# Two-layer trunk: window pooling, differential attention, gated linear attention, squared-ReLU MLP

A Trainium2 kernel in Tile, and a series of changes to it. Each change is traced through the code, then its result is given.

Each of two layers splits scaled activations into high and low float32r parts and projects them on the PE into PSUM. It then runs gated linear attention in 64-token chunks, a 16-unit differential attention loop over four heads, and window pooling. Projection jobs sit in the queue `todo` and are issued in slices by `fill`, whose budgets place them between the attention matmuls. Inside this phase the PE order is the order of the code (`tc.manual_schedule`), while the other engines follow tracked dependencies and the free slots of each tag. The branches write `yh` and `yl`, `output` contracts them into `h`, and a squared-ReLU MLP follows. The last layer ends in a norm that is stored by DMA.

## The inputs

The reference program's inputs, by name, type and shape:

~~~text
x: float32 [1, 512, 1024]
norm1_g: float32 [2, 1024]
w_in: float32 [2, 1024, 2576]
pool_w: float32 [2, 4, 64, 64]
pool_scale: float32 [2, 256]
diff_lq1: float32 [2, 64]
diff_lk1: float32 [2, 64]
diff_lq2: float32 [2, 64]
diff_lk2: float32 [2, 64]
diff_norm_g: float32 [2, 512]
gla_w_gate2: float32 [2, 16, 128]
gla_b_gate: float32 [2, 128]
gla_norm_g: float32 [2, 256]
w_out: float32 [2, 1024, 1024]
norm2_g: float32 [2, 1024]
w_mlp1: float32 [2, 1024, 4096]
w_mlp2: float32 [2, 4096, 1024]
final_norm_g: float32 [1024]
~~~

## The kernel

This version passes the check below.

~~~python
import math
from contextlib import ExitStack
import concourse.bass as bass
import concourse.tile as tile
from concourse import mybir
from concourse._compat import with_exitstack
F32 = mybir.dt.float32
F32R = mybir.dt.float32r
I32 = mybir.dt.int32
AF = mybir.ActivationFunctionType
ALU = mybir.AluOpType
AX = mybir.AxisListType
PSUM = bass.MemoryType.PSUM
P = 128
L = 2
D = 1024
T = 512
KT = D // P
NT = T // P
DFF = 4096
FT = DFF // P
EPS = 1e-6
CHUNK = 64
NCH = T // CHUNK
DH = 4
GH = 4
GK = 32
GV = 64
HALF = 2
W = 16 + T
BIG = 1.0e30
LEAD = [(0, 0), (1, 0), (2, 0), (3, 0), (0, 1), (1, 1), (2, 1), (3, 1)] + [(k, m) for k in range(4, KT) for m in range(2)]
GF = (1.3, 1.3, 3.3, 6.5, 2.0, 1.6, 3.0, 0.7, 5.0, 1.0)
SF = (3.5, 3.5, 3.6, 3.6, 3.6, 4.2, 4.2, 4.2, 4.2, 4.2, 3.5, 3.5, 3.5, 3.0, 3.0, 3.0)
C_G1 = 0
C_G2 = C_G1 + L * KT
C_GF = C_G2 + L * KT
C_PS = C_GF + KT
C_DG = C_PS + L * 2
C_GG = C_DG + L * DH
C_LQ = C_GG + L * 2
C_END = C_LQ + L * 4 * 64
K_ID = 0
K_TRI = K_ID + P
K_HM = K_TRI + P
K_PF = K_HM + 256
K_IW = K_PF + 32
K_END = K_IW + 2
@with_exitstack
def trunk(ctx: ExitStack, tc: tile.TileContext, xt, wfm, wdv, wgv, wout, wm1, wm2, poolw, wg2, par, con, msk, out):
    nc = tc.nc
    nc.scalar.preload_act_table_set("natural_log_exp_and_others")
    cst = ctx.enter_context(tc.tile_pool(name="cst", bufs=1))
    res = ctx.enter_context(tc.tile_pool(name="res", bufs=1))
    wp = ctx.enter_context(tc.tile_pool(name="wp", bufs=3))
    sm = ctx.enter_context(tc.tile_pool(name="sm", bufs=2))
    pm = ctx.enter_context(tc.tile_pool(name="pm", bufs=2, space=PSUM))
    pc = ctx.enter_context(tc.tile_pool(name="pc", bufs=2, space=PSUM))
    pt_ = ctx.enter_context(tc.tile_pool(name="pt", bufs=1, space=PSUM))
    po_ = ctx.enter_context(tc.tile_pool(name="po", bufs=1, space=PSUM))
    def load(src, n=1024):
        raw = wp.tile([P, 1024], F32, name="raw", bufs=2)[:, 0:n]
        nc.sync.dma_start(out=raw, in_=src)
        return raw
    h = [res.tile([P, T], F32, name=f"h{k}") for k in range(KT)]
    pr = cst.tile([P, C_LQ], F32, name="pr")
    nc.scalar.dma_start(out=pr, in_=par[:, 0:C_LQ])
    first = []
    for k in range(KT):
        if k in (0, 3):
            first.append(load(wfm[0, k // 3]))
        nc.sync.dma_start(out=h[k], in_=xt[k])
    cn = cst.tile([P, K_END], F32, name="cn")
    nc.sync.dma_start(out=cn, in_=con)
    mk = cst.tile([P, P], I32, name="mk")
    nc.sync.dma_start(out=mk, in_=msk)
    ident = cn[:, K_ID:K_ID + P]
    tri = cn[:, K_TRI:K_TRI + P]
    hm = cn[:, K_HM:K_HM + 256]
    ones = cst.tile([P, P], F32, name="ones")
    nc.vector.memset(ones, 1.0)
    onesd = cst.tile([P, 1], F32, name="onesd")
    nc.vector.memset(onesd, 1.0 / D)
    mhalf = cst.tile([P, 16], F32, name="mhalf")
    nc.vector.memset(mhalf, -0.5)
    ke = cst.tile([P, NT, 2, P], F32, name="ke")
    atm = [cst.tile([P, GH, P], F32, name=f"atm{t}") for t in range(2)]
    ggs = cst.tile([P, NT, 17], F32, name="ggs")
    for z in (ke, *atm):
        nc.gpsimd.memset(z, 0.0)
    nc.gpsimd.memset(ggs, 1.0)
    def split(dst_h, dst_l, src, scale=None):
        if scale is None:
            nc.scalar.copy(out=dst_h, in_=src)
            nc.vector.tensor_sub(dst_l, src, dst_h.bitcast(F32))
        else:
            nc.scalar.activation(dst_h, src, AF.Copy, scale=scale)
            nc.vector.scalar_tensor_tensor(out=dst_l, in0=src, scalar=scale, in1=dst_h.bitcast(F32),
                                           op0=ALU.mult, op1=ALU.subtract)
    def cut(raw):
        n = raw.shape[1]
        wh = wp.tile([P, 1024], F32R, name="wh")[:, 0:n]
        wl = wp.tile([P, 1024], F32R, name="wl")[:, 0:n]
        split(wh, wl, raw)
        return wh, wl
    def weights(src, n=1024):
        return cut(load(src, n))
    def mm3(ps, sh, sl, mh, ml, first, last):
        nc.tensor.matmul(ps, sh, mh, start=first, stop=False)
        nc.tensor.matmul(ps, sh, ml, start=False, stop=False)
        nc.tensor.matmul(ps, sl, mh, start=False, stop=last)
    def square_acc(acc, src, first):
        if first:
            nc.scalar.activation(acc, src, AF.Square)
        else:
            sq = sm.tile([P, T], F32, name="sq")
            nc.scalar.activation(sq, src, AF.Square)
            nc.vector.tensor_add(acc, acc, sq)
    def token_norm(acc, squared):
        pt = pt_.tile([P, T], F32, name="pst", tag="pt")
        for t in range(NT):
            nc.tensor.matmul(pt[:, t:t + 1], acc[:, t * P:(t + 1) * P], onesd, start=True, stop=True)
        return diag(pt, NT, squared)
    def diag(pt, n, squared):
        ms = sm.tile([P, NT], F32, name="ms")[:, 0:n]
        nc.vector.tensor_scalar(out=ms, in0=pt[:, 0:n], scalar1=EPS, scalar2=None, op0=ALU.add)
        rt = sm.tile([P, NT], F32, name="rt")[:, 0:n]
        if squared:
            nc.vector.reciprocal(out=rt, in_=ms)
        else:
            nc.gpsimd.tensor_tensor(out=rt, in0=ms, in1=mhalf[:, 0:n], op=ALU.pow)
        dg = sm.tile([P, NT, P], F32, name="dg", tag="sq")[:, 0:n]
        nc.vector.tensor_tensor(out=dg, in0=ident.unsqueeze(1).broadcast_to([P, n, P]),
                                in1=rt.unsqueeze(2).broadcast_to([P, n, P]), op=ALU.mult)
        return rt, dg
    def across(dg, pool=sm, tag="rb"):
        n = dg.shape[1] * P
        pb = po_.tile([P, T], F32, name="psb", tag="po")[:, 0:n]
        nc.tensor.matmul(pb, ones, dg.rearrange("p a b -> p (a b)"), start=True, stop=True)
        rb = pool.tile([P, n], F32, name="rb", tag=tag, bufs=1)
        nc.scalar.copy(out=rb, in_=pb)
        return rb
    lam_init = [0.8 - 0.6 * math.exp(-0.3 * l) for l in range(L)]
    lamn = cst.tile([P, L], F32, name="lamn")
    gd = cst.tile([P, L, DH], F32, name="gd")
    def finish(op, acc, n, last):
        w = T // 2
        sq = sm.tile([P, T], F32, name="sq")[:, 0:w]
        nc.scalar.activation(sq, last, AF.Square)
        pt = pt_.tile([P, T], F32, name="pst", tag="pt")
        for t in range(2):
            nc.tensor.matmul(pt[:, t:t + 1], acc[:, n][:, t * P:(t + 1) * P], onesd, start=True, stop=False)
            nc.tensor.matmul(pt[:, t:t + 1], sq[:, t * P:(t + 1) * P], onesd, start=False, stop=True)
        rb = across(diag(pt, 2, False)[1], op, f"rb{n.start}")
        for k in range(KT):
            o = op.tile([P, w], F32, name="o", bufs=12)
            nc.vector.scalar_tensor_tensor(out=o, in0=h[k][:, n], scalar=pr[:, C_GF + k:C_GF + k + 1], in1=rb,
                                           op0=ALU.mult, op1=ALU.mult)
            (nc.sync, nc.scalar)[k % 2].dma_start(out=out[k][:, n], in_=o)
    for l in range(L):
        g1 = [pr[:, C_G1 + l * KT + k:C_G1 + l * KT + k + 1] for k in range(KT)]
        g2 = [pr[:, C_G2 + l * KT + k:C_G2 + l * KT + k + 1] for k in range(KT)]
        uh = [res.tile([P, T], F32R, name="uh", tag=f"uh{k}") for k in range(KT)]
        ul = [res.tile([P, T], F32R, name="ul", tag=f"ul{k}") for k in range(KT)]
        lead = []
        for k in range(KT):
            split(uh[k], ul[k], h[k], g1[k])
            if l == 0 and k in (0, 3):
                lead.append(cut(first[k // 3]))
        if l == 0:
            acc = sm.tile([P, T], F32, name="acc", bufs=1)
            for k in range(KT):
                square_acc(acc, h[k], k == 0)
        with ExitStack() as ph:
            at = ph.enter_context(tc.tile_pool(name=f"at{l}", bufs=1))
            a2 = ph.enter_context(tc.tile_pool(name=f"a2{l}", bufs=2))
            yh = [at.tile([P, T], F32R, name=f"yh{k}") for k in range(KT)]
            yl = [at.tile([P, T], F32R, name=f"yl{k}") for k in range(KT)]
            def tmp(name):
                return a2.tile([P, W], F32, name=name, tag="w", bufs=4)[:, 0:T]
            def pair(name, tag, dt=F32):
                return at.tile([P, 2, T], dt, name=name, tag=tag)
            live, todo, done, held = [], [], set(), {"p8", "p10"}
            def advance():
                n = sum(len(j["src"]) for j in live)
                for j in todo:
                    if j["w"] is None:
                        n += len(j["src"])
                        if n > 3:
                            break
                        j["w"] = [weights(x, x.shape[1]) for x in j["src"]]
                        live.append(j)
            def run(j):
                yield from j["body"](j["w"])
                live.remove(j)
            current = [None]
            def fill(us, upto=None):
                if upto in done:
                    return
                while us > 0 or upto:
                    if current[0] is None:
                        if not todo or todo[0]["name"] in held:
                            assert not upto
                            return
                        advance()
                        j = todo.pop(0)
                        current[0] = (j["name"], run(j))
                    name, gen = current[0]
                    try:
                        us -= next(gen)
                    except StopIteration:
                        current[0] = None
                        done.add(name)
                        if name == upto:
                            return
            def add(name, src, body):
                todo.append(dict(name=name, src=src, body=body, w=None))
            def project(m, store):
                def body(w):
                    wh, wl = w[0]
                    ps = pm.tile([P, T], F32, name="psm", tag="pm")
                    for k in range(KT):
                        s = slice(k * P, (k + 1) * P)
                        mm3(ps, wh[:, s], wl[:, s], uh[k], ul[k], k == 0, k == KT - 1)
                        yield 0.65
                    store(ps)
                add(f"p{m}", [wfm[l, m]], body)
            def bytoken(name, srcs, nk, width, store):
                def body(w):
                    for t in range(NT):
                        ts = slice(t * P, (t + 1) * P)
                        ps = pm.tile([P, T], F32, name="psm", tag="pm")[:, 0:width]
                        for k in range(KT):
                            wh, wl = w[k // nk]
                            s = slice((k % nk) * width, (k % nk + 1) * width)
                            nc.tensor.matmul(ps, uh[k][:, ts], wh[:, s], start=k == 0, stop=False)
                            nc.tensor.matmul(ps, uh[k][:, ts], wl[:, s], start=False, stop=False)
                            nc.tensor.matmul(ps, ul[k][:, ts], wh[:, s], start=False, stop=k == KT - 1)
                            yield 0.34
                        store(t, ps)
                add(name, srcs, body)
            order = ph.enter_context(tc.manual_schedule(engines={mybir.EngineType.PE}))
            edqd = pair("edqd", "A1")
            ed, qd = edqd[:, 0], edqd[:, 1]
            kikd = pair("kikd", "A2")
            ki, kd = kikd[:, 0], kikd[:, 1]
            qbd = [a2.tile([P, 2, GH, P], F32, name="qbd", tag="pp", bufs=4) for _ in range(2)]
            for z in qbd:
                nc.gpsimd.memset(z, 0.0)
            gv = at.tile([P, NT, 256], F32, name="gv")
            w2 = at.tile([17, P], F32, name="w2")
            eg = pair("eg", "eg")
            norm = {}
            def store_gv(t, ps):
                rt = norm["rt"]
                nc.scalar.activation(gv[:, t], ps[:, :256], AF.Copy, scale=rt[:, t:t + 1])
                nc.scalar.activation(ggs[:, t, 0:16], ps[:, 256:272], AF.Copy, scale=rt[:, t:t + 1])
            def store_gate(j):
                def done(ps):
                    r_ = tmp("r_")
                    nc.vector.tensor_tensor(out=r_, in0=ps, in1=norm["rb"], op=ALU.mult)
                    e_ = eg[:, j]
                    nc.scalar.activation(e_, r_, AF.Exp, scale=-1.0)
                    nc.vector.tensor_scalar(out=e_, in0=e_, scalar1=1.0, scalar2=None, op0=ALU.add)
                    for t in range(NT):
                        ts = slice(t * P, (t + 1) * P)
                        nc.vector.reciprocal(out=e_[:, ts], in_=e_[:, ts])
                    nc.vector.scalar_tensor_tensor(out=e_, in0=r_, scalar=pr[:, C_GG + 2 * l + j:C_GG + 2 * l + j + 1],
                                                   in1=e_, op0=ALU.mult, op1=ALU.mult)
                return done
            v = at.tile([P, NT, 512], F32, name="v")
            prep = {}
            def store_queries(hd):
                def done(ps):
                    q = tmp("q")
                    nc.vector.scalar_tensor_tensor(out=q, in0=ps, scalar=-0.125, in1=norm["rb"],
                                                   op0=ALU.mult, op1=ALU.mult)
                    sq_ = pair("sq_", "BA"[hd % 2] + "0", F32R)
                    nc.scalar.copy(out=sq_[0:64, 0], in_=q[0:64])
                    nc.vector.tensor_sub(sq_[64:128, 0], q[0:64], sq_[0:64, 0].bitcast(F32))
                    nc.scalar.copy(out=sq_[64:128, 1], in_=q[64:128])
                    nc.vector.tensor_sub(sq_[0:64, 1], q[64:128], sq_[64:128, 1].bitcast(F32))
                    prep[hd] = [sq_]
                return done
            def store_keys(hd):
                def done(ps):
                    kk = tmp("kk")
                    nc.vector.tensor_tensor(out=kk, in0=ps, in1=norm["rb"], op=ALU.mult)
                    kh = pair("kh", "BA"[hd % 2] + "1", F32R)
                    kl = at.tile([P, T], F32R, name="kl", tag=f"kl{hd % 2}")
                    for m in range(2):
                        src = slice(64 * m, 64 * m + 64)
                        oth = slice(64 - 64 * m, 128 - 64 * m)
                        nc.scalar.copy(out=kh[src, m], in_=kk[src])
                        nc.scalar.copy(out=kh[oth, m], in_=kk[src])
                        nc.vector.tensor_sub(kl[src], kk[src], kh[src, m].bitcast(F32))
                    prep[hd] += [kh, kl]
                return done
            def store_values(n):
                def done(t, ps):
                    nc.scalar.activation(v[:, t, n * 256:(n + 1) * 256], ps, AF.Copy, scale=norm["rt"][:, t:t + 1])
                return done
            rows = {}
            def scores(u):
                hd, i = u // NT, u % NT
                sq_, kh, kl = prep[hd]
                if i == 0:
                    rows[hd] = [sm.tile([P, NT, 2], F32, name=n) for n in ("sums", "rec")]
                sums, rec = rows[hd]
                nk = (i + 1) * P
                ps = pc.tile([P, 2, T], F32, name="psc", tag="pc")
                for m in range(2):
                    qs = sq_[:, m, i * P:(i + 1) * P]
                    hi = slice(64 * m, 64 * m + 64)
                    nc.tensor.matmul(ps[:, m, :nk], qs, kh[:, m, :nk], start=True, stop=False)
                    nc.tensor.matmul(ps[:, m, :nk], qs[hi], kl[hi, :nk], start=False, stop=True)
                nc.vector.memset(ps[0:64, :, nk - 64:nk], BIG)
                mn = sm.tile([P, 2], F32, name="mn", bufs=4)
                nc.vector.tensor_reduce(out=mn, in_=ps[:, :, :nk], axis=AX.X, op=ALU.min)
                pp = a2.tile([P, 2, T], F32, name="pp", tag="pp", bufs=4)
                for m in range(2):
                    nc.scalar.activation(pp[:, m, :nk], ps[:, m, :nk], AF.Exp, bias=mn[:, m:m + 1], scale=-1.0,
                                         accum_out=sums[:, i, m:m + 1])
                nc.vector.reciprocal(out=rec[:, i], in_=sums[:, i])
                cc = sm.tile([P, 1], F32, name="cc")
                nc.vector.scalar_tensor_tensor(out=cc, in0=sums[:, i, 0:1], scalar=lamn[:, l:l + 1],
                                               in1=rec[:, i, 1:2], op0=ALU.mult, op1=ALU.mult)
                a = pp[:, 0, :nk]
                nc.vector.scalar_tensor_tensor(out=a, in0=pp[:, 1, :nk], scalar=cc, in1=a, op0=ALU.mult, op1=ALU.add)
                prep["a", u] = a
            def turn(u):
                i = u % NT
                nk = (i + 1) * P
                a = prep.pop(("a", u))
                ptr = pt_.tile([P, T], F32, name="ptr", tag="pt")
                for j in range(i + 1):
                    nc.tensor.transpose(ptr[:, j * P:(j + 1) * P], a[:, j * P:(j + 1) * P], ident)
                aT = a2.tile([P, T], F32, name="aT", tag="aT")
                nc.scalar.copy(out=aT[:, :nk], in_=ptr[:, :nk])
                prep["t", u] = aT
            def apply(u):
                hd, i = u // NT, u % NT
                aT = prep.pop(("t", u))
                if i == 0:
                    prep["o", hd] = po_.tile([P, T], F32, name="po", tag="po")
                po = prep["o", hd]
                for j in range(i + 1):
                    nc.tensor.matmul(po[:, i * P:(i + 1) * P], aT[:, j * P:(j + 1) * P],
                                     v[:, j, hd * P:(hd + 1) * P], start=j == 0, stop=j == i)
                if i == NT - 1:
                    head_norm(hd, po)
            def head_norm(hd, po):
                sums, rec = rows[hd]
                sqo = tmp("sqd")
                nc.scalar.activation(sqo, po, AF.Square)
                ss = sm.tile([P, NT], F32, name="ssd")
                nc.vector.tensor_reduce(out=ss, in_=sqo.rearrange("p (t e) -> p t e", t=NT), axis=AX.X, op=ALU.add)
                r0 = rec[:, :, 0]
                rr = sm.tile([P, NT], F32, name="rr")
                nc.vector.tensor_tensor(out=rr, in0=r0, in1=r0, op=ALU.mult)
                nc.vector.scalar_tensor_tensor(out=ss, in0=ss, scalar=1.0 / P, in1=rr, op0=ALU.mult, op1=ALU.mult)
                nc.vector.tensor_scalar(out=ss, in0=ss, scalar1=EPS, scalar2=None, op0=ALU.add)
                rs = sm.tile([P, NT], F32, name="rsd")
                nc.gpsimd.tensor_tensor(out=rs, in0=ss, in1=mhalf[:, 0:NT], op=ALU.pow)
                nc.vector.tensor_tensor(out=rs, in0=rs, in1=r0, op=ALU.mult)
                od = tmp("od").rearrange("p (t e) -> p t e", t=NT)
                nc.vector.tensor_tensor(out=od, in0=po.rearrange("p (t e) -> p t e", t=NT),
                                        in1=rs.unsqueeze(2).broadcast_to([P, NT, P]), op=ALU.mult)
                prep["d", hd] = od
            def finish_head(hd):
                od = prep.pop(("d", hd))
                ptd = pt_.tile([P, T], F32, name="ptd", tag="pt")
                for i in range(NT):
                    nc.tensor.transpose(ptd[:, i * P:(i + 1) * P], od[:, i], ident)
                split(yh[2 + hd], yl[2 + hd], ptd, gd[:, l, hd:hd + 1])
            pool = {}
            def store_means(j):
                def done(ps):
                    wt = [a2.tile([P, W], F32, name="pl", tag="w", bufs=4) for _ in range(3)]
                    pp = wt[0]
                    nc.gpsimd.memset(pp[:, 0:16], 0.0)
                    nc.vector.tensor_tensor(out=pp[:, 16:], in0=ps, in1=norm["rb"], op=ALU.mult)
                    pw = a2.tile([P, P], F32, name="pw", bufs=1)
                    nc.sync.dma_start(out=pw, in_=poolw[l, j])
                    pwr = a2.tile([P, 2, P], F32R, name="pwr", bufs=1)
                    pwh, pwl = pwr[:, 0], pwr[:, 1]
                    split(pwh, pwl, pw)
                    cur = pp
                    shifts = (1, 2) if j == 0 else (1, 2, 4, 8)
                    for n, sh in enumerate(shifts):
                        last = n == len(shifts) - 1
                        nxt = wt[1 + n % 2]
                        r = slice(64, 128) if last else slice(0, 128)
                        if last:
                            nc.vector.tensor_copy(out=nxt[0:64, 16:], in_=cur[0:64, 16:])
                        nc.vector.tensor_copy(out=nxt[r, 0:sh], in_=cur[r, 0:sh])
                        nc.vector.tensor_add(nxt[r, sh:], cur[r, sh:], cur[r, 0:W - sh])
                        cur = nxt
                    nc.vector.tensor_tensor(out=cur[:, 16:32], in0=cur[:, 16:32],
                                            in1=cn[:, K_PF + 16 * j:K_PF + 16 * (j + 1)], op=ALU.mult)
                    pd = pp[:, 16:]
                    nc.vector.scalar_tensor_tensor(out=pd, in0=cur[:, 16:], scalar=cn[:, K_IW + j:K_IW + j + 1],
                                                   in1=pd, op0=ALU.mult, op1=ALU.subtract)
                    pdr = a2.tile([P, 2, T], F32R, name="pdr", bufs=1)
                    split(pdr[:, 0], pdr[:, 1], pd)
                    pool[j] = pwh, pwl, pdr
                return done
            def mix(j):
                pwh, pwl, pdr = pool[j]
                pq = pt_.tile([P, T], F32, name="pq", tag="pt")
                mm3(pq, pwh, pwl, pdr[:, 0], pdr[:, 1], True, True)
                split(yh[j], yl[j], pq, pr[:, C_PS + 2 * l + j:C_PS + 2 * l + j + 1])
            ready = {}
            KO = (6, 7, 2, 3, 4, 0, 1, 5)
            def output(m, n0, n1):
                def body(w):
                    if n0 == 0:
                        ready[m] = w[0], pm.tile([P, T], F32, name="psm", tag="pm")
                    (wh, wl), ps = ready[m]
                    for n in range(n0, n1):
                        k = KO[n]
                        s = slice(k * P, (k + 1) * P)
                        mm3(ps, wh[:, s], wl[:, s], yh[k], yl[k], n == 0, n == KT - 1)
                        yield 0.65
                    if n1 == KT:
                        store_output(m, ps)
                add(f"o{m}", [wout[l, m]] if n0 == 0 else [], body)
            project(2, store_gate(0))
            project(3, store_gate(1))
            project(4, store_queries(0))
            project(5, store_keys(0))
            bytoken("v0", [wdv[l, 0, j] for j in range(2)], 4, 256, store_values(0))
            project(6, store_queries(1))
            project(7, store_keys(1))
            project(8, store_queries(2))
            project(9, store_keys(2))
            project(10, store_queries(3))
            bytoken("v1", [wdv[l, 1, j] for j in range(2)], 4, 256, store_values(1))
            project(11, store_keys(3))
            project(12, store_means(0))
            project(13, store_means(1))
            ws = lead or [weights(wfm[l, m]) for m in range(2)]
            pqk = [pm.tile([P, T], F32, name="psm", tag="pm") for _ in range(2)]
            for k, m in LEAD:
                s = slice(k * P, (k + 1) * P)
                mm3(pqk[m], ws[m][0][:, s], ws[m][1][:, s], uh[k], ul[k], k == 0, k == KT - 1)
            nc.scalar.activation(qd, pqk[0], AF.Copy, scale=GK ** -0.5)
            nc.vector.tensor_copy(out=kd, in_=pqk[1])
            bytoken("gv", [wgv[l, :, j * 816:min(j * 816 + 816, 2176)] for j in range(3)], 3, 272, store_gv)
            todo.insert(0, todo.pop())
            if l == 0:
                fill(2.7)
            norm["rt"], dg = token_norm(acc, False)
            fill(2.7)
            norm["rb"] = rb = across(dg)
            nc.vector.tensor_tensor(out=kd, in0=kd, in1=rb, op=ALU.mult)
            nc.vector.tensor_tensor(out=qd, in0=qd, in1=rb, op=ALU.mult)
            fill(0, "gv")
            nc.sync.dma_start(out=w2, in_=wg2[l])
            fill(GF[0])
            pg = pt_.tile([P, T], F32, name="pg", tag="pt")
            for t in range(NT):
                nc.tensor.matmul(pg[0:17, t * P:(t + 1) * P], ggs[:, t], ident, start=True, stop=True)
            ggt = tmp("ggt")[0:17]
            nc.vector.tensor_copy(out=ggt, in_=pg[0:17])
            fill(GF[1])
            pg = po_.tile([P, T], F32, name="pg2", tag="po")
            for t in range(NT):
                nc.tensor.matmul(pg[:, t * P:(t + 1) * P], ggt[:, t * P:(t + 1) * P], w2, start=True, stop=True)
            ab = tmp("ab")
            nc.scalar.activation(ab, pg, AF.Abs)
            nc.scalar.activation(ab, ab, AF.Exp, scale=-1.0)
            nc.scalar.activation(ab, ab, AF.Ln, bias=1.0)
            la = tmp("la")
            nc.vector.scalar_tensor_tensor(out=la, in0=pg, scalar=0.0, in1=ab, op0=ALU.min, op1=ALU.subtract)
            fill(GF[2])
            pb = pt_.tile([P, T], F32, name="pb", tag="pt")
            for t in range(NT):
                nc.tensor.matmul(pb[:, t * P:(t + 1) * P], la[:, t * P:(t + 1) * P], tri, start=True, stop=True)
            bc = tmp("bc")
            nc.scalar.copy(out=bc, in_=pb)
            bc3 = bc.rearrange("p (c i) -> p c i", i=CHUNK)
            eee = pair("eee", "A0")
            ep, en = eee[:, 0], eee[:, 1]
            nc.vector.tensor_tensor(out=ed.rearrange("p (c i) -> p c i", i=CHUNK),
                                    in0=bc3[:, :, CHUNK - 1:CHUNK].broadcast_to([P, NCH, CHUNK]),
                                    in1=bc3, op=ALU.subtract)
            nc.scalar.activation(ed, ed, AF.Exp)
            nc.scalar.activation(en, bc, AF.Exp, scale=-1.0)
            nc.scalar.activation(ep, bc, AF.Exp)
            dec = at.tile([P, NCH], F32, name="dec")
            nc.scalar.activation(dec, bc3[:, :, CHUNK - 1], AF.Exp)
            nc.vector.tensor_tensor(out=ed, in0=kd, in1=ed, op=ALU.mult)
            nc.vector.tensor_tensor(out=ki, in0=kd, in1=en, op=ALU.mult)
            nc.vector.tensor_tensor(out=qd, in0=qd, in1=ep, op=ALU.mult)
            for hh in range(GH):
                r = slice(hh * GK, (hh + 1) * GK)
                for j in range(2):
                    nc.gpsimd.tensor_copy(out=qbd[j][r, :, hh, :],
                                          in_=qd[r, j * 256:(j + 1) * 256].rearrange("p (t i) -> p t i", t=2))
            fill(GF[3])
            pk = po_.tile([P, T], F32, name="pk", tag="po")
            for t in range(NT):
                nc.tensor.transpose(pk[:, t * P:(t + 1) * P], ed[:, t * P:(t + 1) * P], ident)
            pk3 = pk.rearrange("p (t d) -> p t d", t=NT)
            nc.vector.tensor_copy(out=ke[0:64, :, 0, :], in_=pk3[0:64])
            nc.vector.tensor_copy(out=ke[64:128, :, 1, :], in_=pk3[64:128])
            fill(GF[4])
            st = []
            for half in range(2):
                n = 4 - half
                pu = pc.tile([P, 4, 256], F32, name="pu", tag="pc")
                for c in range(4 * half, 4 * half + n):
                    nc.tensor.matmul(pu[:, c % 4], ke[:, c // 2, c % 2, :], gv[:, c // 2, :], start=True, stop=True)
                sts = a2.tile([P, 4, 256], F32, name="sts", tag="pp", bufs=4)
                nc.vector.tensor_tensor(out=sts[:, 0:n], in0=pu[:, 0:n],
                                        in1=hm.unsqueeze(1).broadcast_to([P, n, 256]), op=ALU.mult)
                st += [sts[:, c] for c in range(n)]
            for c in range(1, NCH - 1):
                nc.vector.scalar_tensor_tensor(out=st[c], in0=st[c - 1], scalar=dec[:, c:c + 1], in1=st[c],
                                               op0=ALU.mult, op1=ALU.add)
            pas = []
            for t2 in range(2):
                fill(GF[5])
                pa = pc.tile([P, 2, T], F32, name="pa", tag="pc")
                for j in range(2):
                    nc.tensor.matmul(pa[:, j], ki[:, (2 * t2 + j) * P:(2 * t2 + j + 1) * P],
                                     qbd[t2][:, j].rearrange("p h i -> p (h i)"), start=True, stop=True)
                pas.append(pa)
            fill(GF[6])
            po = pc.tile([P, NT, 256], F32, name="pog", tag="pc")
            for t in range(NT):
                am = atm[t % 2]
                nc.vector.copy_predicated(out=am, mask=mk.unsqueeze(1).broadcast_to([P, GH, P]),
                                          data=pas[t // 2][:, t % 2].rearrange("p (h i) -> p h i", h=GH))
                for hh in range(GH):
                    e = slice(hh * GV, (hh + 1) * GV)
                    nc.tensor.matmul(po[:, t, e], am[:, hh, :], gv[:, t, e], start=t % 2 == 0 and hh == 0, stop=False,
                                     skip_group_check=True)
                for j in range(2):
                    c = 2 * t + j
                    if c > 0:
                        nc.tensor.matmul(po[64 * j:64 * j + 64, t], qd[:, c * CHUNK:(c + 1) * CHUNK], st[c - 1],
                                         start=False, stop=j == 1, skip_group_check=True)
                fill(GF[7])
            on = a2.tile([P, NT, 256], F32, name="on", tag="pp", bufs=4)
            nc.scalar.activation(on, po, AF.Square)
            ss = sm.tile([P, NT * GH], F32, name="ss")
            nc.vector.tensor_reduce(out=ss, in_=on.rearrange("p t (h e) -> p (t h) e", h=GH), axis=AX.X, op=ALU.add)
            nc.vector.tensor_scalar(out=ss, in0=ss, scalar1=1.0 / GV, scalar2=EPS, op0=ALU.mult, op1=ALU.add)
            rs = sm.tile([P, NT * GH], F32, name="rs")
            nc.gpsimd.tensor_tensor(out=rs, in0=ss, in1=mhalf, op=ALU.pow)
            nc.vector.tensor_tensor(out=on.rearrange("p t (h e) -> p (t h) e", h=GH),
                                    in0=po.rearrange("p t (h e) -> p (t h) e", h=GH),
                                    in1=rs.unsqueeze(2).broadcast_to([P, NT * GH, GV]), op=ALU.mult)
            if l == 0:
                lqs = tmp("lqs")
                nc.sync.dma_start(out=lqs, in_=par[:, C_LQ:C_END])
                lq = lqs.rearrange("p (l f d) -> p l f d", l=L, f=4)
                for i in range(L):
                    for j in range(2):
                        nc.vector.tensor_mul(lq[:, i, 2 * j], lq[:, i, 2 * j], lq[:, i, 2 * j + 1])
                lsum = sm.tile([P, L, 2], F32, name="lsum")
                nc.vector.tensor_reduce(out=lsum, in_=lqs.rearrange("p (l j f d) -> p l j f d", l=L, j=2, f=2)[:, :, :, 0], axis=AX.X,
                                        op=ALU.add)
                lexp = sm.tile([P, L, 2], F32, name="lexp")
                nc.scalar.activation(lexp, lsum, AF.Exp)
                for i in range(L):
                    nc.vector.scalar_tensor_tensor(
                        out=lamn[:, i:i + 1], in0=lexp[:, i, 1:2], scalar=-lam_init[i], in1=lexp[:, i, 0:1],
                        op0=ALU.add, op1=ALU.subtract)
                for i in range(L):
                    nc.vector.tensor_scalar(out=gd[:, i], in0=pr[:, C_DG + i * DH:C_DG + (i + 1) * DH],
                                            scalar1=1.0 - lam_init[i], scalar2=None, op0=ALU.mult)
            fill(0, "p5")
            fill(GF[8])
            scores(0)
            fill(GF[9])
            for j, (pool_, tag) in enumerate(((pt_, "pt"), (po_, "po"))):
                pt2 = pool_.tile([P, T], F32, name="pt2", tag=tag)
                for t in range(NT):
                    nc.tensor.transpose(pt2[:, t * P:(t + 1) * P], on[:, t, j * P:(j + 1) * P], ident)
                nc.vector.tensor_tensor(out=eg[:, j], in0=pt2, in1=eg[:, j], op=ALU.mult)
                split(yh[6 + j], yl[6 + j], eg[:, j])
            fill(0, "v0")
            scores(1)
            fill(0, "p6")
            nu = NT * DH
            for u in range(nu):
                f = SF[u]
                i = u % NT
                if u > NT and i == 2:
                    finish_head(u // NT - 1)
                if u == 15:
                    mix(0)
                if u + 2 < nu:
                    if i == 2:
                        fill(0, f"p{5 + 2 * ((u + 2) // NT)}")
                    scores(u + 2)
                held.discard({1: "p8", 5: "p10"}.get(u))
                fill(f * 0.4)
                if u == 10:
                    fill(0, "v1")
                if i == 2:
                    apply(u - 2)
                if u > 0 and i != 1:
                    apply(u - 1)
                fill(f * 0.4)
                turn(u)
                fill(f * 0.2)
                if u == 12:
                    fill(0, "p13")
                    output(0, 0, 4)
                    output(1, 0, 4)
                if u == 14:
                    output(0, 4, 5)
                    output(1, 4, 5)
                if u == 15:
                    output(0, 5, 6)
                    output(1, 5, 6)
            fill(1.0)
            apply(nu - 1)
            mix(1)
            output(0, 6, 7)
            output(1, 6, 7)
            fill(100.0)
            finish_head(DH - 1)
            acc = sm.tile([P, T], F32, name="acc", bufs=1)
            zh = [res.tile([P, T], F32R, name="zh", tag=f"uh{k}") for k in range(KT)]
            zl = [res.tile([P, T], F32R, name="zl", tag=f"ul{k}") for k in range(KT)]
            def store_output(m, ps):
                nc.vector.tensor_add(h[m], h[m], ps)
                square_acc(acc, h[m], m == 0)
                split(zh[m], zl[m], h[m], g2[m])
            for m in range(KT):
                output(m, 7 if m < 2 else 0, KT)
            fill(1000.0)
        with ExitStack() as ph:
            mp = ph.enter_context(tc.tile_pool(name=f"mp{l}", bufs=2))
            r2 = across(token_norm(acc, True)[1])
            acc = sm.tile([P, T], F32, name="acc", bufs=1)
            for hf in range(HALF):
                sh_, sl_ = [], []
                for m in range(FT // HALF):
                    wh, wl = weights(wm1[l, hf * (FT // HALF) + m])
                    ps = pm.tile([P, T], F32, name="psm", tag="pm")
                    for k in range(KT):
                        s = slice(k * P, (k + 1) * P)
                        mm3(ps, wh[:, s], wl[:, s], zh[k], zl[k], k == 0, k == KT - 1)
                    rl = mp.tile([P, T], F32, name="rl")
                    nc.scalar.activation(rl, ps, AF.Relu)
                    s2 = mp.tile([P, T], F32, name="s2")
                    nc.vector.tensor_mul(s2, rl, rl)
                    a_h = mp.tile([P, T], F32R, name=f"sh{m}", bufs=1)
                    a_l = mp.tile([P, T], F32R, name=f"sl{m}", bufs=1)
                    split(a_h, a_l, s2)
                    sh_.append(a_h)
                    sl_.append(a_l)
                nk = FT // HALF
                for m in range(KT):
                    end = hf == HALF - 1 and m == KT - 1 and l == L - 1
                    ws = [weights(wm2[l, hf, m, q]) for q in range(2)]
                    for n0 in range(0, T, T // 2 if end else T):
                        n1 = n0 + (T // 2 if end else T)
                        n = slice(n0, n1)
                        ps = pm.tile([P, T], F32, name="psm", tag="pm")[:, n]
                        for k in range(nk):
                            wh, wl = ws[k // 8]
                            s = slice((k % 8) * P, (k % 8 + 1) * P)
                            mm3(ps, wh[:, s], wl[:, s], sh_[k][:, n], sl_[k][:, n], k == 0, k == nk - 1)
                        tm = mp.tile([P, T], F32, name="tm")[:, n]
                        nc.vector.tensor_tensor(out=tm, in0=ps, in1=r2[:, n], op=ALU.mult)
                        nc.vector.tensor_add(h[m][:, n], h[m][:, n], tm)
                        if end:
                            finish(mp, acc, n, h[m][:, n])
                    if hf == HALF - 1 and not end:
                        square_acc(acc, h[m], m == 0)
def kernel(**inputs):
    import numpy as np
    import concourse.bacc as bacc
    from concourse.bass_utils import run_bass_kernel_spmd as run
    a = {n: np.asarray(v) for n, v in inputs.items()}
    f32 = np.float32
    def tiles(w):
        k, m = w.shape
        return w.reshape(k // P, P, m // P, P).transpose(2, 1, 0, 3).reshape(m // P, P, k)
    off = np.cumsum([0, 256, 512, 512, 512, 128, 128, 256, 256, 16])
    wfm, wdv, wgv, wout, wm1, wm2 = [], [], [], [], [], []
    for l in range(L):
        w = a["w_in"][l]
        pool_, dq, dk, dv, gq, gk, gvv, gr, gg = (w[:, off[i]:off[i + 1]] for i in range(9))
        cols = [gq, gk, gr]
        for hd in range(DH):
            cols += [dq[:, hd * P:(hd + 1) * P], dk[:, hd * P:(hd + 1) * P]]
        cols.append(pool_)
        wfm.append(tiles(np.concatenate(cols, axis=1)))
        wdv.append(dv.reshape(2, 4, P, 2, 256).transpose(3, 0, 2, 1, 4).reshape(2, 2, P, 1024))
        g = np.concatenate([gvv, gg], axis=1)
        wgv.append(g.reshape(KT, P, 272).transpose(1, 0, 2).reshape(P, KT * 272))
        wout.append(tiles(a["w_out"][l]))
        wm1.append(tiles(a["w_mlp1"][l]))
        w = a["w_mlp2"][l].reshape(HALF, 2, 8 * P, D)
        wm2.append(np.stack([np.stack([tiles(w[i, j]) for j in range(2)], axis=1) for i in range(HALF)]))
    poolw = np.zeros((L, 2, P, P), f32)
    for l in range(L):
        for g in range(4):
            r = slice(64 * (g % 2), 64 * (g % 2) + 64)
            poolw[l, g // 2, r, r] = a["pool_w"][l, g]
    wg2 = np.concatenate([a["gla_w_gate2"], a["gla_b_gate"][:, None, :]], axis=1)
    def col(v):
        return v.reshape(-1, P).T
    lq = np.stack([a["diff_lq1"], a["diff_lk1"], a["diff_lq2"], a["diff_lk2"]], axis=1).reshape(1, -1)
    par = np.concatenate([col(a["norm1_g"]), col(a["norm2_g"]), col(a["final_norm_g"]), col(a["pool_scale"]),
                          col(a["diff_norm_g"]), col(a["gla_norm_g"]), np.broadcast_to(lq, (P, lq.shape[1]))], axis=1)
    i = np.arange(P)
    same = (i[:, None] // CHUNK == i[None, :] // CHUNK) & (i[:, None] <= i[None, :])
    con = np.zeros((P, K_END), f32)
    con[:, K_ID:K_ID + P] = np.eye(P)
    con[:, K_TRI:K_TRI + P] = same / 16.0
    con[:, K_HM:K_HM + 256] = i[:, None] // GK == np.arange(256)[None, :] // GV
    for j in range(2):
        win = np.where(i < 64, (2, 8)[j], (4, 16)[j])[:, None]
        con[:, K_PF + 16 * j:K_PF + 16 * (j + 1)] = win / np.minimum(np.arange(16)[None, :] + 1, win)
        con[:, K_IW + j:K_IW + j + 1] = 1.0 / win
    msk = same.astype(np.int32)
    xt = a["x"][0].T.reshape(KT, P, T)
    arrays = dict(xt=xt, wfm=np.stack(wfm), wdv=np.stack(wdv), wgv=np.stack(wgv), wout=np.stack(wout),
                  wm1=np.stack(wm1), wm2=np.stack(wm2), poolw=poolw, wg2=wg2, par=par, con=con, msk=msk)
    nc = bacc.Bacc("TRN2", target_bir_lowering=False, num_devices=1)
    feed, args = {}, []
    for n, v in arrays.items():
        v = np.ascontiguousarray(v)
        feed[f"in_{n}"] = v
        args.append(nc.dram_tensor(f"in_{n}", v.shape, mybir.dt.from_np(v.dtype), kind="ExternalInput").ap())
    o = nc.dram_tensor("out_0", (KT, P, T), F32, kind="ExternalOutput").ap()
    with tile.TileContext(nc) as tc:
        trunk(tc, *args, o)
    r = run(nc, [feed], core_ids=[0])
    got = np.asarray(r.results[0]["out_0"])
    return np.ascontiguousarray(got.reshape(D, T).T).reshape(1, T, D)
~~~

## The check

Each version is built for the chip and then run in the instruction-level simulator with its race detector on. The run must end, and the outputs must be finite and agree with the reference within bounds. A version can fail by a data race (a PSUM bank conflict among them), a semaphore race, a deadlock, NaN or inf, wrong values, a read of memory that it has not written, or a refusal by the build. The simulator fills memory that was never written with NaN and refuses most reads of bytes that still belong to an earlier tile. Tile gives a tile its slot at its first write; tiles of one tag take their slots in the order in which the code first writes them, while other ready work may be reordered; a deadlock over slots is found when the kernel is built.

## Change 1, to the kernel above

~~~diff
--- before.py
+++ after.py
@@ -490,8 +490,8 @@
             nc.scalar.activation(ep, bc, AF.Exp)
             dec = at.tile([P, NCH], F32, name="dec")
             nc.scalar.activation(dec, bc3[:, :, CHUNK - 1], AF.Exp)
-            nc.vector.tensor_tensor(out=ed, in0=kd, in1=ed, op=ALU.mult)
             nc.vector.tensor_tensor(out=ki, in0=kd, in1=en, op=ALU.mult)
+            nc.vector.tensor_tensor(out=kd, in0=kd, in1=ed, op=ALU.mult)
             nc.vector.tensor_tensor(out=qd, in0=qd, in1=ep, op=ALU.mult)
             for hh in range(GH):
                 r = slice(hh * GK, (hh + 1) * GK)
@@ -501,7 +501,7 @@
             fill(GF[3])
             pk = po_.tile([P, T], F32, name="pk", tag="po")
             for t in range(NT):
-                nc.tensor.transpose(pk[:, t * P:(t + 1) * P], ed[:, t * P:(t + 1) * P], ident)
+                nc.tensor.transpose(pk[:, t * P:(t + 1) * P], kd[:, t * P:(t + 1) * P], ident)
             pk3 = pk.rearrange("p (t d) -> p t d", t=NT)
             nc.vector.tensor_copy(out=ke[0:64, :, 0, :], in_=pk3[0:64])
             nc.vector.tensor_copy(out=ke[64:128, :, 1, :], in_=pk3[64:128])
~~~

The decayed GLA keys are now written over `kd`, after the product that fills `ki`, and the transposes into `pk` read `kd` in place of `ed`. Two things are to be checked: whether `ki` is formed from `kd` before the decay is multiplied into it, and whether `kd`, as the transposes read it, holds the keys times the exponential in `ed`.

`kd` holds the normalised keys after `nc.vector.tensor_tensor(out=kd, in0=kd, in1=rb, op=ALU.mult)`. The first product after `dec` is `nc.vector.tensor_tensor(out=ki, in0=kd, in1=en, op=ALU.mult)`. Only then does `nc.vector.tensor_tensor(out=kd, in0=kd, in1=ed, op=ALU.mult)` write `kd`, and the tracked dependency holds that write behind the read. `ki` is `kikd[:, 0]` and `kd` is `kikd[:, 1]`, so the write also leaves `ki` untouched. `ki` is keys times the exponential of `-bc`, with no chunk decay in it.

`ed` is the chunk-end `bc` minus `bc`, put through `AF.Exp` in place, and it is still that when the product reads it. Input and output of the product name the same elements in the same order. The Trainium skill, "VectorE: DVE Perf Modes", gives `tensor_tensor` no mode that splits one tensor over two ports, so each element is read before it is replaced. The four transposes read `kd` after this write, so `pk` and `ke` receive keys times decay, the same product that `ed` carried.

Verdict: it passes the check.

Result: the version passed the check.

## Change 2, on top of change 1

~~~diff
--- before.py
+++ after.py
@@ -29,9 +29,8 @@
 HALF = 2
 W = 16 + T
 BIG = 1.0e30
-LEAD = [(0, 0), (1, 0), (2, 0), (3, 0), (0, 1), (1, 1), (2, 1), (3, 1)] + [(k, m) for k in range(4, KT) for m in range(2)]
-GF = (1.3, 1.3, 3.3, 6.5, 2.0, 1.6, 3.0, 0.7, 5.0, 1.0)
-SF = (3.5, 3.5, 3.6, 3.6, 3.6, 4.2, 4.2, 4.2, 4.2, 4.2, 3.5, 3.5, 3.5, 3.0, 3.0, 3.0)
+GF = (1.3, 1.3, 3.3, 4.0, 2.0, 1.0, 3.0, 0.7, 5.0, 1.0)
+SF = (3.0,) * 16
 C_G1 = 0
 C_G2 = C_G1 + L * KT
 C_GF = C_G2 + L * KT
@@ -287,13 +286,14 @@
                     kk = tmp("kk")
                     nc.vector.tensor_tensor(out=kk, in0=ps, in1=norm["rb"], op=ALU.mult)
                     kh = pair("kh", "BA"[hd % 2] + "1", F32R)
-                    kl = at.tile([P, T], F32R, name="kl", tag=f"kl{hd % 2}")
+                    kl = pair("kl", "BA"[hd % 2] + "2", F32R)
                     for m in range(2):
                         src = slice(64 * m, 64 * m + 64)
                         oth = slice(64 - 64 * m, 128 - 64 * m)
                         nc.scalar.copy(out=kh[src, m], in_=kk[src])
                         nc.scalar.copy(out=kh[oth, m], in_=kk[src])
-                        nc.vector.tensor_sub(kl[src], kk[src], kh[src, m].bitcast(F32))
+                        nc.vector.tensor_sub(kl[src, m], kk[src], kh[src, m].bitcast(F32))
+                        nc.vector.tensor_sub(kl[oth, m], kk[src], kh[src, m].bitcast(F32))
                     prep[hd] += [kh, kl]
                 return done
             def store_values(n):
@@ -311,9 +311,8 @@
                 ps = pc.tile([P, 2, T], F32, name="psc", tag="pc")
                 for m in range(2):
                     qs = sq_[:, m, i * P:(i + 1) * P]
-                    hi = slice(64 * m, 64 * m + 64)
                     nc.tensor.matmul(ps[:, m, :nk], qs, kh[:, m, :nk], start=True, stop=False)
-                    nc.tensor.matmul(ps[:, m, :nk], qs[hi], kl[hi, :nk], start=False, stop=True)
+                    nc.tensor.matmul(ps[:, m, :nk], qs, kl[:, m, :nk], start=False, stop=True)
                 nc.vector.memset(ps[0:64, :, nk - 64:nk], BIG)
                 mn = sm.tile([P, 2], F32, name="mn", bufs=4)
                 nc.vector.tensor_reduce(out=mn, in_=ps[:, :, :nk], axis=AX.X, op=ALU.min)
@@ -411,7 +410,7 @@
                 mm3(pq, pwh, pwl, pdr[:, 0], pdr[:, 1], True, True)
                 split(yh[j], yl[j], pq, pr[:, C_PS + 2 * l + j:C_PS + 2 * l + j + 1])
             ready = {}
-            KO = (6, 7, 2, 3, 4, 0, 1, 5)
+            KO = (6, 7, 2, 3, 0, 4, 1, 5)
             def output(m, n0, n1):
                 def body(w):
                     if n0 == 0:
@@ -434,18 +433,19 @@
             project(7, store_keys(1))
             project(8, store_queries(2))
             project(9, store_keys(2))
+            bytoken("v1", [wdv[l, 1, j] for j in range(2)], 4, 256, store_values(1))
+            project(12, store_means(0))
             project(10, store_queries(3))
-            bytoken("v1", [wdv[l, 1, j] for j in range(2)], 4, 256, store_values(1))
             project(11, store_keys(3))
-            project(12, store_means(0))
             project(13, store_means(1))
             ws = lead or [weights(wfm[l, m]) for m in range(2)]
             pqk = [pm.tile([P, T], F32, name="psm", tag="pm") for _ in range(2)]
-            for k, m in LEAD:
+            for k in range(KT):
                 s = slice(k * P, (k + 1) * P)
-                mm3(pqk[m], ws[m][0][:, s], ws[m][1][:, s], uh[k], ul[k], k == 0, k == KT - 1)
+                for m in range(2):
+                    mm3(pqk[m], ws[m][0][:, s], ws[m][1][:, s], uh[k], ul[k], k == 0, k == KT - 1)
             nc.scalar.activation(qd, pqk[0], AF.Copy, scale=GK ** -0.5)
-            nc.vector.tensor_copy(out=kd, in_=pqk[1])
+            nc.scalar.copy(out=kd, in_=pqk[1])
             bytoken("gv", [wgv[l, :, j * 816:min(j * 816 + 816, 2176)] for j in range(3)], 3, 272, store_gv)
             todo.insert(0, todo.pop())
             if l == 0:
@@ -485,8 +485,8 @@
             nc.vector.tensor_tensor(out=ed.rearrange("p (c i) -> p c i", i=CHUNK),
                                     in0=bc3[:, :, CHUNK - 1:CHUNK].broadcast_to([P, NCH, CHUNK]),
                                     in1=bc3, op=ALU.subtract)
+            nc.scalar.activation(en, bc, AF.Exp, scale=-1.0)
             nc.scalar.activation(ed, ed, AF.Exp)
-            nc.scalar.activation(en, bc, AF.Exp, scale=-1.0)
             nc.scalar.activation(ep, bc, AF.Exp)
             dec = at.tile([P, NCH], F32, name="dec")
             nc.scalar.activation(dec, bc3[:, :, CHUNK - 1], AF.Exp)
@@ -584,38 +584,32 @@
                 split(yh[6 + j], yl[6 + j], eg[:, j])
             fill(0, "v0")
             scores(1)
-            fill(0, "p6")
+            fill(0, "p7")
             nu = NT * DH
             for u in range(nu):
                 f = SF[u]
-                i = u % NT
-                if u > NT and i == 2:
-                    finish_head(u // NT - 1)
-                if u == 15:
-                    mix(0)
                 if u + 2 < nu:
-                    if i == 2:
+                    if u % 4 == 2:
                         fill(0, f"p{5 + 2 * ((u + 2) // NT)}")
                     scores(u + 2)
                 held.discard({1: "p8", 5: "p10"}.get(u))
                 fill(f * 0.4)
-                if u == 10:
-                    fill(0, "v1")
-                if i == 2:
-                    apply(u - 2)
-                if u > 0 and i != 1:
+                if u > 0:
+                    if u == 9:
+                        fill(0, "v1")
                     apply(u - 1)
+                if u in (6, 10, 14):
+                    finish_head(u // 4 - 1)
+                if u == 11:
+                    mix(0)
                 fill(f * 0.4)
                 turn(u)
                 fill(f * 0.2)
-                if u == 12:
+                if u == 11:
                     fill(0, "p13")
-                    output(0, 0, 4)
-                    output(1, 0, 4)
+                    output(0, 0, 5)
+                    output(1, 0, 5)
                 if u == 14:
-                    output(0, 4, 5)
-                    output(1, 4, 5)
-                if u == 15:
                     output(0, 5, 6)
                     output(1, 5, 6)
             fill(1.0)
~~~

The attention loop, job queue, fill budgets and `KO` are rearranged, and `kl` becomes a `pair` tile under tags `B2` and `A2`, used at full height in `scores`. Two things are to be checked: whether `kl` of head 1 takes `A2` only after the last PE reads of `ki` and `kd`, and whether each queued `output` step follows the `mix` or `finish_head` that writes its `yh` and `yl`.

`kikd` owns tag `A2`; the PE reads `kd` in the transposes into `pk` and `ki` in the two `pa` rounds. `kl` of head 1 is written at the end of `p7`. After `gv` the queue holds `p2` to `p5` (32 steps of 0.65), `v0` (32 of 0.34) and `p6`, 36.9 in all, before `p7`. The seven fills ahead of the second `pa` ask for 13.9, each overshooting by less than 0.65. In the fixed PE order those reads come first. `held` keeps `p8` behind `scores(3)` and `p10` behind `scores(7)`, so heads 2 and 3 also find their slots released. Both halves of `kl[:, m]` are written before the full-height matmul.

`KO` runs 6, 7, 2, 3, 0, 4, 1, 5. The five steps queued at the end of `u == 11` follow the splits into `yh[6]` and `yh[7]`, `finish_head(0)` at 6, `finish_head(1)` at 10 and `mix(0)` at 11. `p12`, which fills `pool[0]`, precedes `p11`, forced at `u == 10`. Step 5 follows `finish_head(2)` at 14, step 6 follows `mix(1)`, and step 7 follows `finish_head(DH - 1)`.

Verdict: it passes the check.

Result: the version passed the check.

## Change 3, on top of change 2

~~~diff
--- before.py
+++ after.py
@@ -485,13 +485,13 @@
             nc.vector.tensor_tensor(out=ed.rearrange("p (c i) -> p c i", i=CHUNK),
                                     in0=bc3[:, :, CHUNK - 1:CHUNK].broadcast_to([P, NCH, CHUNK]),
                                     in1=bc3, op=ALU.subtract)
+            nc.scalar.activation(ed, ed, AF.Exp)
             nc.scalar.activation(en, bc, AF.Exp, scale=-1.0)
-            nc.scalar.activation(ed, ed, AF.Exp)
             nc.scalar.activation(ep, bc, AF.Exp)
             dec = at.tile([P, NCH], F32, name="dec")
             nc.scalar.activation(dec, bc3[:, :, CHUNK - 1], AF.Exp)
+            nc.vector.tensor_tensor(out=ed, in0=kd, in1=ed, op=ALU.mult)
             nc.vector.tensor_tensor(out=ki, in0=kd, in1=en, op=ALU.mult)
-            nc.vector.tensor_tensor(out=kd, in0=kd, in1=ed, op=ALU.mult)
             nc.vector.tensor_tensor(out=qd, in0=qd, in1=ep, op=ALU.mult)
             for hh in range(GH):
                 r = slice(hh * GK, (hh + 1) * GK)
~~~

The exponentials into `ed` and `en` swap order, and the product of `kd` and `ed` goes to `ed`, ahead of the one that fills `ki`. Two things are to be checked: whether the buffer that the transposes into `pk` read holds the decayed keys, and whether `ki` is formed from `kd` without that decay.

In the version it starts from, the transposes read `kd[:, t * P:(t + 1) * P]`, and this diff leaves that line alone. The line that wrote the decay into `kd` is replaced by `nc.vector.tensor_tensor(out=ed, in0=kd, in1=ed, op=ALU.mult)`. The last write to `kd` before the transposes is now `nc.vector.tensor_tensor(out=kd, in0=kd, in1=rb, op=ALU.mult)`, the normalisation. `pk` and both halves of `ke` therefore hold keys without decay, and the decayed product in `ed` is not what the PE reads.

`ki` is keys times `en`, taken from a `kd` into which no line writes the decay, so the products inside each chunk in `pa` are right. The swapped exponentials change nothing: `en` reads `bc`, and `ed` rewrites itself.

The matmuls into `pu` sum each chunk's keys at full weight, where the state at the chunk's end needs a factor below 1 on positions 0 to 62. `st` passes these sums on through `dec`, and `qd` reads `st[c - 1]` for every `c > 0`. Each read finds written, finite data; tokens from 64 onward get wrong values.

Verdict: it gives wrong values.

Result: the version gave wrong values.

~~~text
output 0 (1, 512, 1024): relative error 3.713e-01 (under 2e-2 is asked for); farthest at (0, 270, 395): -2.7294600009918213 for 0.16428405046463013
~~~

## Change 4, on top of change 2

~~~diff
--- before.py
+++ after.py
@@ -179,7 +179,7 @@
                 return a2.tile([P, W], F32, name=name, tag="w", bufs=4)[:, 0:T]
             def pair(name, tag, dt=F32):
                 return at.tile([P, 2, T], dt, name=name, tag=tag)
-            live, todo, done, held = [], [], set(), {"p8", "p10"}
+            live, todo = [], []
             def advance():
                 n = sum(len(j["src"]) for j in live)
                 for j in todo:
@@ -194,12 +194,9 @@
                 live.remove(j)
             current = [None]
             def fill(us, upto=None):
-                if upto in done:
-                    return
                 while us > 0 or upto:
                     if current[0] is None:
-                        if not todo or todo[0]["name"] in held:
-                            assert not upto
+                        if not todo:
                             return
                         advance()
                         j = todo.pop(0)
@@ -209,12 +206,11 @@
                         us -= next(gen)
                     except StopIteration:
                         current[0] = None
-                        done.add(name)
                         if name == upto:
                             return
             def add(name, src, body):
                 todo.append(dict(name=name, src=src, body=body, w=None))
-            def project(m, store):
+            def project(m, done):
                 def body(w):
                     wh, wl = w[0]
                     ps = pm.tile([P, T], F32, name="psm", tag="pm")
@@ -222,9 +218,9 @@
                         s = slice(k * P, (k + 1) * P)
                         mm3(ps, wh[:, s], wl[:, s], uh[k], ul[k], k == 0, k == KT - 1)
                         yield 0.65
-                    store(ps)
+                    done(ps)
                 add(f"p{m}", [wfm[l, m]], body)
-            def bytoken(name, srcs, nk, width, store):
+            def bytoken(name, srcs, nk, width, done):
                 def body(w):
                     for t in range(NT):
                         ts = slice(t * P, (t + 1) * P)
@@ -236,7 +232,7 @@
                             nc.tensor.matmul(ps, uh[k][:, ts], wl[:, s], start=False, stop=False)
                             nc.tensor.matmul(ps, ul[k][:, ts], wh[:, s], start=False, stop=k == KT - 1)
                             yield 0.34
-                        store(t, ps)
+                        done(t, ps)
                 add(name, srcs, body)
             order = ph.enter_context(tc.manual_schedule(engines={mybir.EngineType.PE}))
             edqd = pair("edqd", "A1")
@@ -589,14 +585,9 @@
             for u in range(nu):
                 f = SF[u]
                 if u + 2 < nu:
-                    if u % 4 == 2:
-                        fill(0, f"p{5 + 2 * ((u + 2) // NT)}")
                     scores(u + 2)
-                held.discard({1: "p8", 5: "p10"}.get(u))
                 fill(f * 0.4)
                 if u > 0:
-                    if u == 9:
-                        fill(0, "v1")
                     apply(u - 1)
                 if u in (6, 10, 14):
                     finish_head(u // 4 - 1)
~~~

The `done` and `held` sets go, along with the loop's `fill` calls up to a key projection or `v1`, so `fill` stops only on budget, a name finishing, or an empty queue. Two things are to be checked: whether `p5` is still unfinished when `fill(0, "p5")` is called, and whether `p8` and `p10` are issued only where their `sq_` slots can be freed by earlier `scores`.

After `gv`, the fills `GF[0]` to `GF[6]`, with `GF[5]` twice, issue 2+2+6+7+4+2+2+5 = 30 steps of 0.65. The `GF[7]` fill after `t == 0` adds 2, making 32, all of `p2` to `p5`; the next one finishes `p5` and starts `v0`. `fill(0, "p5")` then looks for a name already past, with no `done` to stop it, and drains the queue. The rest of `v0`, `p6` to `p9`, `v1`, `p12`, `p10`, `p11` and `p13` enter the fixed PE order ahead of `scores(0)`.

`p8` and `p9` put `q` and `kk` in two of the four `w` slots. Their copies need `B0` and `B1`, held by head 0's `sq_` and `kh` until `scores(3)`. `p12` takes the other two slots with `wt[0]` and `wt[1]`; `wt[2]` waits, and both stay held.

`q` of `p10` and `kk` of `p11` stand behind `wt[2]` in tag `w`, so their `ps` tiles keep both `pm` slots. `p13` needs a third, and the PE stops there. `scores(0)` to `scores(3)` stand behind it, so `B0` and `B1` never free: a deadlock.

Verdict: it deadlocks.

Result: the version deadlocked.

~~~text
DeadlockException: Deadlock detected!
Tile pwr_1265 (needed by I-1266, InstTensorCopy from kernel.py::93) is waiting for a slot of tag 'pwr' (without tag= or offset=, a tile's tag is its name) of pool 'a20' (bufs=1); all of that tag's slots are held by pwr_1145.
Tile sq__937 (needed by I-938, InstTensorCopy from kernel.py::274) is waiting for a slot of tag 'B0' of pool 'at0' (bufs=1); all of that tag's slots are held by sq__606.
Tile kh_981 (needed by I-983, InstTensorCopy from kernel.py::289) is waiting for a slot of tag 'B1' of pool 'at0' (bufs=1); all of that tag's slots are held by kh_667.
Tile pl_1140 (needed by I-1150, InstTensorCopy from kernel.py::390) is waiting for a slot of tag 'w' of pool 'a20' (bufs=4); all of that tag's slots are held by kk_979, pl_1138, pl_1139, q_935.
[cut]
~~~
